# A change to a kernel

A Trainium2 kernel in raw Bass for eight cores. Each change is traced through the code before it is run; then its result is given, and at the end why.

## The inputs

From the reference program:

~~~python
D_MODEL = 1024
BATCH = 8
SEQ = 4096
DEPTH = 2
EPS = 1e-6
N_BRANCH = 4
BRANCH_WIDTH = D_MODEL // 2
GRID_W = 64
FNET_GROUPS = 4
FNET_GROUP_DIM = BRANCH_WIDTH // FNET_GROUPS
NAT_HEADS = 8
NAT_HEAD_DIM = BRANCH_WIDTH // NAT_HEADS
WIN_ROWS = 8
WIN_COLS = 16
CONV_WIDTH = 31
CONV_PAD = CONV_WIDTH // 2
CHUNK = 128
SGU_GROUPS = 4
SGU_GROUP_DIM = BRANCH_WIDTH // SGU_GROUPS
W_ = BRANCH_WIDTH
IN_SPLITS = (W_, 4 * W_, 6 * W_, 8 * W_, 12 * W_)
IN_COLS = 12 * W_ + N_BRANCH * D_MODEL
def setup_inputs(seed: int = 0) -> dict:
    key = jax.random.key(seed)
    ks = jax.random.split(key, 16)
    f32 = jnp.float32
    L, D, W = DEPTH, D_MODEL, BRANCH_WIDTH
    return {
        "x": jax.random.normal(ks[0], (BATCH, SEQ, D), f32),
        "norm_g": 1.0 + 0.02 * jax.random.normal(ks[1], (L, D), f32),
        "w_in": jax.random.normal(ks[2], (L, D, IN_COLS), f32) * D ** -0.5,
        "nat_rpb": 0.02 * jax.random.normal(ks[3], (L, NAT_HEADS, 2 * WIN_ROWS - 1, 2 * WIN_COLS - 1), f32),
        "conv_w": jax.random.normal(ks[4], (L, CONV_WIDTH, W), f32) * CONV_WIDTH ** -0.5,
        "conv_b": 0.01 * jax.random.normal(ks[5], (L, W), f32),
        "conv_ln_g": 1.0 + 0.02 * jax.random.normal(ks[6], (L, W), f32),
        "conv_ln_b": 0.01 * jax.random.normal(ks[7], (L, W), f32),
        "sgu_ln_g": 1.0 + 0.02 * jax.random.normal(ks[8], (L, W), f32),
        "sgu_ln_b": 0.01 * jax.random.normal(ks[9], (L, W), f32),
        "sgu_w": jax.random.normal(ks[10], (L, SGU_GROUPS, CHUNK, CHUNK), f32) * CHUNK ** -0.5,
        "sgu_b": 1.0 + 0.02 * jax.random.normal(ks[11], (L, SGU_GROUPS, CHUNK), f32),
        "w_branch": jax.random.normal(ks[12], (L, N_BRANCH, W, D), f32) * W ** -0.5,
        "w_out": jax.random.normal(ks[13], (L, D, D), f32) * D ** -0.5,
        "final_g": 1.0 + 0.02 * jax.random.normal(ks[14], (D,), f32),
    }
~~~

## The kernel

This version passes the check below. Parts that the changes do not touch are left out, as marked.

~~~python
import contextlib
import numpy as np
import ml_dtypes
import concourse.bass as bass
import concourse.mybir as mybir
from concourse.bass_utils import run_bass_kernel_spmd
F32 = mybir.dt.float32
BF16 = mybir.dt.bfloat16
AF = mybir.ActivationFunctionType
ALU = mybir.AluOpType
NPBF = ml_dtypes.bfloat16
T = 4096
D = 1024
W = 512
L = 2
EPS = 1e-6
def host_consts():
    c = {}
    c["ident"] = np.eye(128, dtype=np.float32).astype(NPBF)
    m = np.arange(128)
    ang = 2 * np.pi * np.outer(m, m) / 128.0
    s128 = 1.0 / np.sqrt(128.0)
# ... lines 23 to 25 left out
    C, S = np.cos(phi) / 8.0, np.sin(phi) / 8.0
# ... lines 27 to 44 left out
def conv_taps(w):
    w = np.concatenate([w, np.zeros((L, 1, W), np.float32)], axis=1)
    w = w.reshape(L, 8, 4, 16, 32).transpose(0, 2, 4, 1, 3)
    return np.ascontiguousarray(w).reshape(L, 128, 128)
# ... lines 49 to 54 left out
        for at, r0, k_row0, nrow in ((0, 24, 20, 16), (512, 0, 0, 12), (896, 56, 52, 12)):
# ... lines 56 to 66 left out
    def __init__(self, first=None):
        self.first = first
        self.n = {}
        self.count = {}
        self.place = {}
    def tick(self, name, key, by=1):
        self.n[name] = self.n.get(name, 0) + by
        self.count[name, key] = self.n[name]
        return by
    def frees(self, name, key, bank_key, by=1):
        self.tick(name, key, by)
        self.place["freed", bank_key] = (name, self.n[name])
        return by
    def at(self, name, key):
        return 1 if self.first is None else self.first.count[name, key]
    def freed(self, bank_key):
        return (None, 0) if self.first is None else self.first.place["freed", bank_key]
    def put_bank(self, key, b):
        self.place["bank", key] = b
    def bank(self, key):
        return 0 if self.first is None else self.first.place["bank", key]
def write(book):
    nc = bass.Bass("TRN2", target_bir_lowering=False)
    def din(name, shape, dt=F32):
        return nc.dram_tensor(name, list(shape), dt, kind="ExternalInput")
# ... lines 92 to 110 left out
    out_t = nc.dram_tensor("out", [T, D], F32, kind="ExternalOutput")
    def scratch(name, shape, dt=BF16):
        return nc.dram_tensor(name, list(shape), dt, kind="Internal")
# ... lines 114 to 124 left out
    NBF = 103 * 1024
    SB = stack.enter_context(nc.sbuf_tensor("sb", [128, NBF], BF16))
    SBF = SB.bitcast(F32)
    PSH = [stack.enter_context(nc.psum_tensor("ps%d" % i, [128, 512], F32)) for i in range(8)]
    PS = [p[:] for p in PSH]
    PSB = [p.bitcast(BF16)[:] for p in PSH]
    class Arena:
        def __init__(self, base=0):
            self.off = base
        def bf(self, n):
            o = self.off
            self.off += (n + 31) // 32 * 32
            assert self.off <= NBF, self.off
            return SB[:, o:o + n]
        def f32(self, n):
            o = self.off
            self.off += (2 * n + 31) // 32 * 32
            assert self.off <= NBF, self.off
            return SBF[:, o // 2:o // 2 + n]
# ... lines 144 to 148 left out
    neghalf = A0.f32(4)
# ... lines 150 to 152 left out
    BASE = A0.off
    TOPW = NBF - 16 * D
# ... lines 155 to 161 left out
    SH = A1.off
# ... lines 163 to 185 left out
    XW = 540
# ... lines 187 to 234 left out
    TILES = [(hp, j, c) for hp in range(4) for j in range(8) for c in range(4)]
    KEY_COL = (0, 8, 24, 32)
    KIND = (0, 1, 1, 2)
    def by_tile(out, src):
        return (out.rearrange("p (c r w) -> p r c w", c=4, r=8), src.rearrange("p (r c w) -> p r c w", c=4, r=8))
    def key_groups(j):
        return range(max(2 * j - 1, 0), min(2 * j + 3, 16))
    def table_part(j):
        return (1, 512) if j == 0 else (2, 896) if j == 7 else (0, 0)
# ... lines 244 to 251 left out
    sq7s = [A7.f32(D) for _ in range(2)]
    tns = [[A7.bf(512) for _ in range(4)] for _ in range(2)]
    assert A7.off <= SH
    xt7 = [A7.f32(D) for _ in range(4)]
# ... lines 256 to 258 left out
    fg_bc = A7.f32(D)
    ms7s = [A7.f32(1) for _ in range(2)]
    rs7s = [A7.f32(1) for _ in range(2)]
    assert A7.off <= TOPW
    made = {}
    class Sems:
        def __getitem__(self, name):
            if name not in made:
                made[name] = stack.enter_context(nc.semaphore(name))
            return made[name]
    S = Sems()
    tick, frees, at = book.tick, book.frees, book.at
    PHASES = 3
    xsrc = [x_in, x1_d]
    xdst = [x1_d, out_t]
    def bs512(blk):
        return slice(blk * 512, (blk + 1) * 512)
    CHUNKS = [("gateA", 8), ("gate", 10)]
    ORDER = [0, 4, 5, 6, 7, 8, 10, 11, 1, 2, 3, 9] + [12 + c for c in range(8)]
    POS = {idx: p for p, idx in enumerate(ORDER)}
    DST = {1: (qT_d, 0), 2: (kT_d, 0), 3: (vtok_d, 0), 4: (hc_d, 0), 6: (uT_d, 0), 7: (vn_d, 0), 8: (ys_d, 0),
           9: (gu_d, 0), 10: (gu_d, 512), 11: (gu_d, 1024)}
    DST.update({12 + c: (thm_d, 512 * c) for c in range(8)})
    W_COLS = [0, 512, 1024, 1536, 2048, 2560, 3072, 3584] + [4096 + 512 * n for n in range(12)]
    STAGED = [4, 6, 8, 10, 11, 1, 2, 9] + [12 + c for c in range(8)]
    FRONT = []
# ... lines 285 to 291 left out
    MIX = []
# ... lines 293 to 307 left out
    def stage_slot(idx, g):
        return (STAGED.index(idx) * 4 + g) % 2
    def stage_prev(l, idx, g):
        n = STAGED.index(idx) * 4 + g - 2
        return (l, STAGED[n // 4], n % 4) if n >= 0 else None
    def stage1_blocks(grp):
        return ([grp - 1] if grp >= 1 else []) + ([7] if grp == 7 else [])
    def evac_by(kind, idx, g, blk):
        return "dve" if blk % 2 == 0 else "act"
    with nc.Block() as block:
        @block.tensor
        def _(e):
# ... lines 320 to 322 left out
            def bank(key, b=None, of=8):
                if b is None:
                    b = turn[0] % of
                    turn[0] = (b + 1) % of
                if holder[b] is not None:
                    name, v = book.freed(holder[b])
                    if name:
                        e.wait_ge(S[name], v)
                holder[b] = key
                book.put_bank(key, b)
                return b
            def side_bank(key):
                side[0] = (side[0] + 1) % 4
                return bank(key, 4 + side[0])
            def phase_end(p):
                e.drain().then_inc(S["phase_over"], 1)
                e.wait_ge(S["phase_over"], 5 * (p + 1))
            def zrows(l, idx, i):
                b = bank(("z", l, idx, 0, i), of=4)
                for k in range(8):
                    ins = e.matmul(PS[b], lhsT=hT[:, k, i * 128:(i + 1) * 128], rhs=wbuf[POS[idx] % 2][:, k, :],
                                   start=(k == 0), stop=(k == 7))
                ins.then_inc(S["projected"], tick("projected", (l, idx, 0, i)))
            def zgroup(l, idx, g, blk, of=4):
                b = bank(("z", l, idx, g, blk), of=of)
                wv, c0 = wbuf[POS[idx] % 2], g * 128
                if idx in (4, 5):
                    wv, c0 = wbuf[POS[4 + g // 2] % 2], (idx - 4) * 256 + g % 2 * 128
                for k in range(8):
                    ins = e.matmul(PS[b], lhsT=wv[:, k, c0:c0 + 128],
                                   rhs=hT[:, k, bs512(blk)], start=(k == 0), stop=(k == 7))
                ins.then_inc(S["projected"], tick("projected", (l, idx, g, blk)))
            e.wait_ge(S["const_loaded"], 16 * 2)
            for l in range(L):
# ... lines 357 to 435 left out
                def proj():
                    for idx in (11, 1, 2, 3, 9):
                        wn = "weights_loaded%d" % (POS[idx] % 2)
                        e.wait_ge(S[wn], at(wn, (l, idx)))
                        for n in range(32):
                            if idx == 3:
                                zrows(l, idx, n)
                            else:
                                zgroup(l, idx, n // 8, n % 8, 4)
                            yield
                def conv():
                    e.wait_ge(S["taps_built"], at("taps_built", l))
                    for blk in range(10):
                        for g in range(4):
# ... lines 450 to 461 left out
                            if blk < 8:
# ... lines 463 to 465 left out
                                for m in range(8):
                                    for q in range(4):
                                        G = 4 * g + q
# ... lines 469 to 495 left out
                def logits():
                    for n in range(256):
                        idx = 12 + n // 32
                        if n % 32 == 0:
                            wn = "weights_loaded%d" % (POS[idx] % 2)
                            e.wait_ge(S[wn], at(wn, (l, idx)))
                        zgroup(l, idx, n % 32 // 8, n % 8, 4)
                        yield
# ... lines 504 to 564 left out
                def outproj(blk):
                    mT = mTs[blk % 2]
                    e.wait_ge(S["merged"], at("merged", (l, blk, 7)))
                    e.wait_ge(S["out_weights_loaded"], 16 * (l + 1))
                    for tt in range(4):
                        for hf in range(2):
                            b = bank(("o", l, blk, tt, hf))
                            for kd in range(8):
                                ins = e.matmul(PS[b], lhsT=mT[:, kd, tt * 128:(tt + 1) * 128],
                                               rhs=wo[:, kd, hf * 512:(hf + 1) * 512], start=(kd == 0), stop=(kd == 7))
                            ins.then_inc(S["out_projected"], tick("out_projected", (l, blk, tt, hf)))
# ... lines 576 to 594 left out
        def _(e):
            def phase_end(p):
                e.drain().then_inc(S["phase_over"], 1)
                e.wait_ge(S["phase_over"], 5 * (p + 1))
            e.wait_ge(S["const_loaded"], 16 * 2)
            e.wait_ge(S["eps_set"], 1)
            for l in range(L):
                P0 = l * PHASES
                def squares(grp):
                    for i in range(grp * 4, grp * 4 + 4):
                        e.wait_ge(S["x_loaded%d" % (i % 8)], at("x_loaded%d" % (i % 8), (l, i)))
                        if i % 4 == 0 and grp >= 2:
                            e.wait_ge(S["mean_square"], at("mean_square", (l, grp - 2)))
                        if i >= 4:
                            e.wait_ge(S["x_squared"], at("x_squared", (l, i - 4)))
                        e.activation(out=sqj[i % 4], in_=xt[i % 8], func=AF.Square,
                                     accum_out=ms[grp % 2][:, i % 4:i % 4 + 1]).then_inc(S["x_squared"], tick("x_squared", (l, i)))
# ... lines 612 to 679 left out
                def gate(idx, t0):
                    for n in range(32):
                        t = t0 + n
                        key = ("z", l, idx, n // 8, n % 8)
                        e.wait_ge(S["tanh_used"], at("tanh_used", (l, t - 2)))
                        e.wait_ge(S["projected"], at("projected", key[1:]))
                        e.activation(out=thb_[t % 2], in_=PS[book.bank(key)], func=AF.Tanh, scale=0.5).then_inc(
                            S["tanh_done"], tick("tanh_done", (l, t)))
                        yield
                def proj():
                    yield from gate(11, 96)
                    for idx in (1, 2):
                        for n in range(32):
# ... lines 693 to 696 left out
                            if blk % 2 == 1:
# ... lines 698 to 700 left out
                                if idx == 1:
                                    out, src = by_tile(out, src)
                                e.activation(out=out, in_=src, func=AF.Copy, scale=(0.125 if idx == 1 else 1.0)).then_inc(
                                    S["stage_by_act"], frees("stage_by_act", key[1:], key))
                            yield
                    for i in range(32):
                        if i % 2 == 1:
                            v = i % 4
                            e.wait_ge(S["projected"], at("projected", (l, 3, 0, i)))
                            e.wait_ge(S["v_stored%d" % v], at("v_stored%d" % v, (l, 3, i - 4) if i >= 4 else (l, 7, 28 + i)))
                            e.activation(out=vst[v], in_=PS[book.bank(("z", l, 3, 0, i))], func=AF.Copy).then_inc(
                                S["v_by_act"], frees("v_by_act", (l, i), ("z", l, 3, 0, i)))
                        yield
                    yield from gate(9, 128)
                def conv():
                    e.wait_ge(S["conv_gains"], at("conv_gains", (l, 3)))
                    for blk in range(10):
                        for s in range(4):
                            if blk < 8:
# ... lines 720 to 724 left out
                                e.activation(out=cxbs[blk % 2][:, s, :], in_=PS[book.bank(("c", l, blk, s))], func=AF.Identity,
                                             scale=0.5, bias=cv[s][:, 0:1]).then_inc(
                                    S["conv_out"], frees("conv_out", (l, blk, s), ("c", l, blk, s)))
                            if s == 2 and 1 <= blk <= 8:
                                e.wait_ge(S["conv_var"], at("conv_var", (l, blk - 1)))
                                e.activation(out=var5, in_=var5, func=AF.Ln, bias=eps_t).then_inc(
                                    S["conv_var_log"], tick("conv_var_log", (l, blk - 1)))
                                e.wait_ge(S["conv_var_log"], at("conv_var_log", (l, blk - 1)))
                                if blk >= 2:
                                    e.wait_ge(S["conv_normed"], at("conv_normed", (l, blk - 2, 3)))
                                e.activation(out=rstd5, in_=var5, func=AF.Exp, scale=-0.5).then_inc(
                                    S["conv_rstd"], tick("conv_rstd", (l, blk - 1)))
                            if s < 2 and blk >= 2:
                                for g in (2 * s, 2 * s + 1):
# ... lines 739 to 741 left out
                                    e.activation(out=th5s[g], in_=t5s[g], func=AF.Tanh, scale=hg[g], bias=hbv[g])
                                    e.activation(out=y5s[g], in_=t5s[g], func=AF.Identity, scale=hg[g], bias=hbv[g]).then_inc(
                                        S["conv_act"], tick("conv_act", (l, blk - 2, g)))
                            yield
# ... lines 746 to 750 left out
                def logits():
                    for n in range(256):
                        idx, g, blk = 12 + n // 32, n % 32 // 8, n % 8
                        sb_ = stage_slot(idx, g)
                        if blk == 0:
                            e.wait_ge(S["stage_stored%d" % sb_], at("stage_stored%d" % sb_, stage_prev(l, idx, g)))
                        key = ("z", l, idx, g, blk)
                        e.wait_ge(S["projected"], at("projected", key[1:]))
                        e.activation(out=stage[sb_][:, bs512(blk)], in_=PS[book.bank(key)], func=AF.Tanh, scale=0.5).then_inc(
                            S["stage_by_act"], frees("stage_by_act", key[1:], key))
                        yield
                def attention():
                    for s in range(131):
                        if s < 128:
# ... lines 765 to 770 left out
                            for h in range(2):
                                e.wait_ge(S["row_maximum"], at("row_maximum", (l, s, h)))
                                e.activation(out=Ps[s % 3][h][:, 0:nk], in_=PS[book.bank(("qk", l, s, h))][:, 0:nk], func=AF.Exp,
                                             bias=negmax[s % 2][:, h:h + 1], accum_out=sums[s % 2][:, h:h + 1]).then_inc(
                                    S["probs"], frees("probs", (l, s, h), ("qk", l, s, h)))
                        yield
                parts = {"logits": logits(), "attention": attention()}
                for part in MIX2:
                    if part in parts:
                        next(parts[part], None)
                def load_ys(blk):
                    ysn = "ys_loaded%d" % (blk % 2)
                    if blk >= 2:
                        e.wait_ge(S["branch_projected"], at("branch_projected", (l, blk - 2, 7, 3)))
                    for hf in range(2):
                        e.dma_start(out=ysbs[blk % 2][:, hf * 8:(hf + 1) * 8, :],
                                    in_=ys_d.ap()[hf * 1024:(hf + 1) * 1024, bs512(blk)].rearrange("(j p) t -> p j t", p=128)
                                    ).then_inc(S[ysn], tick(ysn, (l, blk, hf), 16))
                def outproj(blk):
                    for tt in range(4):
                        i = blk * 4 + tt
                        b2 = i % 2
                        if l == L - 1:
                            e.wait_ge(S["out_tile"], at("out_tile", (l, i, 1)))
                            if i >= 2:
                                e.wait_ge(S["out_mean_square"], at("out_mean_square", i - 2))
                            e.activation(out=sq7s[b2], in_=xt7[i % 4], func=AF.Square).then_inc(
                                S["out_squared"], tick("out_squared", i))
                            e.wait_ge(S["out_normed"], at("out_normed", i))
                        else:
                            e.wait_ge(S["out_tile"], at("out_tile", (l, i, 1)))
                        on = "out_stored%d" % (i % 4)
                        e.dma_start(out=xdst[l].ap()[i * 128:(i + 1) * 128, :], in_=xt7[i % 4]).then_inc(
                            S[on], tick(on, (l, i), 16))
                for blk in range(8):
                    if blk + 1 < 8:
                        load_ys(blk + 1)
                    if blk > 0:
                        outproj(blk - 1)
                outproj(7)
                if l == L - 1:
                    phase_end(P0 + 3)
        @block.vector
        def _(e):
            def phase_end(p):
                e.drain().then_inc(S["phase_over"], 1)
                e.wait_ge(S["phase_over"], 5 * (p + 1))
            e.memset(zeros, 0.0).then_inc(S["zeros_set"], 1)
            e.memset(eps_t, EPS).then_inc(S["eps_set"], 1)
            e.wait_ge(S["const_loaded"], 16 * 2)
            for l in range(L):
                P0 = l * PHASES
                e.wait_ge(S["norm_gain_loaded"], 16 * (l + 1))
                def scale(grp):
                    e.wait_ge(S["rstd"], at("rstd", (l, grp)))
                    for i in range(grp * 4, grp * 4 + 4):
                        if i >= 8:
                            e.wait_ge(S["h_turned"], at("h_turned", (l, i - 8)))
                        e.scalar_tensor_tensor(out=hb[i % 8], in0=xt[i % 8], scalar=rstd[grp % 2][:, i % 4:i % 4 + 1], in1=g_bc,
                                               op0=ALU.mult, op1=ALU.mult).then_inc(S["h_scaled"], tick("h_scaled", (l, i)))
                scale(0)
                for grp in range(8):
# ... lines 833 to 846 left out
                def inputs():
                    for t in range(32):
# ... lines 849 to 857 left out
                        e.scalar_tensor_tensor(out=stage[sb_][:, bs512(blk)], in0=thb_[t % 2], scalar=1.0,
                                               in1=PS[book.bank(key)], op0=ALU.add, op1=ALU.mult).then_inc(
                            S["tanh_used"], frees("tanh_used", (l, t), key))
                        yield
# ... lines 862 to 872 left out
                    for i in range(33):
# ... lines 874 to 882 left out
                        if i >= 1:
# ... lines 884 to 887 left out
                            e.tensor_scalar(out=vst[v], in0=PS[book.bank(("z", l, 7, 0, i - 1))], scalar1=vmv[v][:, 0:1],
                                            scalar2=rs3s[v], op0=ALU.subtract, op1=ALU.mult).then_inc(
                                S["v_done"], frees("v_done", (l, i - 1), ("z", l, 7, 0, i - 1)))
                        if i < 31:
# ... lines 892 to 939 left out
                def gate(idx, t0):
                    for n in range(32):
                        t, g, blk = t0 + n, n // 8, n % 8
                        sb_ = stage_slot(idx, g)
                        if blk == 0:
                            e.wait_ge(S["stage_stored%d" % sb_], at("stage_stored%d" % sb_, stage_prev(l, idx, g)))
                        key = ("z", l, idx, g, blk)
                        e.wait_ge(S["tanh_done"], at("tanh_done", (l, t)))
                        e.scalar_tensor_tensor(out=stage[sb_][:, bs512(blk)], in0=thb_[t % 2], scalar=1.0, in1=PS[book.bank(key)],
                                               op0=ALU.add, op1=ALU.mult).then_inc(
                            S["tanh_used"], frees("tanh_used", (l, t), key))
                        yield
# ... lines 952 to 978 left out
                def conv():
                    for blk in range(10):
                        for s in range(4):
# ... lines 982 to 1004 left out
                            if s < 2 and blk >= 2:
# ... lines 1006 to 1011 left out
                                for g in (2 * s, 2 * s + 1):
                                    e.wait_ge(S["conv_swish"], at("conv_swish", (l, blk - 2, g)))
                                    e.tensor_tensor(out=gucs[q][:, g, :], in0=y5s[g], in1=gucs[q][:, g, :], op=ALU.mult).then_inc(
                                        S["conv_block"], tick("conv_block", (l, blk - 2, g)))
                            yield
                def gating():
# ... lines 1018 to 1021 left out
                    for g in range(4):
                        e.wait_ge(S["sgu_row_sum"], at("sgu_row_sum", (l, g)))
                        e.scalar_tensor_tensor(out=sbb[:, g, :], in0=PS[book.bank(("r", l, g))], scalar=lncol[:, 4 + g:5 + g],
                                               in1=sbb[:, g, :], op0=ALU.mult, op1=ALU.add).then_inc(
                            S["sgu_bias_built"], frees("sgu_bias_built", (l, g), ("r", l, g)))
                    yield
                    for blk in range(8):
                        for g in range(4):
# ... lines 1030 to 1032 left out
                            if (blk, g) >= (0, 2):
                                e.wait_ge(S["sgu_done"], at("sgu_done", (l, g - 2, blk) if g >= 2 else (l, g + 2, blk - 1)))
                            e.scalar_tensor_tensor(out=mx, in0=PS[book.bank(("m", l, g, blk))], scalar=lncol[:, g:g + 1],
                                                   in1=sbb[:, g, :], op0=ALU.mult, op1=ALU.add).then_inc(
                                S["sgu_biased"], frees("sgu_biased", (l, g, blk), ("m", l, g, blk)))
                            e.wait_ge(S["u_gated"], at("u_gated", (l, blk)))
                            e.wait_ge(S["sgu_biased"], at("sgu_biased", (l, g, blk)))
                            e.tensor_tensor(out=gub[blk % 2][:, g, :], in0=mx, in1=gub[blk % 2][:, g, :],
                                            op=ALU.mult).then_inc(S["sgu_done"], tick("sgu_done", (l, g, blk)))
                            yield
                parts = {"proj": proj(), "conv": conv(), "gating": gating()}
# ... lines 1044 to 1082 left out
                            ins.then_inc(S["attention_block"], frees("attention_block", (l, hp, j), ("y", l, hp, j)))
                        yield
                parts = {"attention": attention()}
                for part in MIX2:
                    if part in parts:
                        next(parts[part], None)
                if l == L - 1:
                    e.wait_ge(S["final_gain_loaded"], 16)
                def outproj(blk):
                    for tt in range(4):
                        i = blk * 4 + tt
                        b2 = i % 2
                        xo = xt7[i % 4]
                        e.wait_ge(S["x7_loaded%d" % (i % 4)], at("x7_loaded%d" % (i % 4), (l, i)))
                        for hf in range(2):
                            key = ("o", l, blk, tt, hf)
                            hs = slice(hf * 512, (hf + 1) * 512)
                            e.wait_ge(S["out_projected"], at("out_projected", key[1:]))
                            e.scalar_tensor_tensor(out=xo[:, hs], in0=PS[book.bank(key)], scalar=0.25, in1=xo[:, hs],
                                                   op0=ALU.mult, op1=ALU.add).then_inc(
                                S["out_tile"], frees("out_tile", (l, i, hf), key))
                        if l == L - 1:
                            e.wait_ge(S["out_squared"], at("out_squared", i))
                            e.tensor_scalar(out=sq7s[b2], in0=sq7s[b2], scalar1=1.0 / D, scalar2=EPS, op0=ALU.mult, op1=ALU.add,
                                            accum_out=ms7s[b2]).then_inc(S["out_mean_square"], tick("out_mean_square", i))
                            e.wait_ge(S["out_rstd"], at("out_rstd", i))
                            e.scalar_tensor_tensor(out=xo, in0=xo, scalar=rs7s[b2], in1=fg_bc, op0=ALU.mult,
                                                   op1=ALU.mult).then_inc(S["out_normed"], tick("out_normed", i))
                pc = 0
                for blk in range(8):
                    mT = mTs[blk % 2]
                    tname = "thm_loaded%d" % (blk % 2)
                    e.wait_ge(S[tname], at(tname, (l, blk, 3)))
                    for dg in range(8):
                        tn = tns[dg % 2]
                        if blk == 0 and dg == 4:
                            e.wait_ge(S["thm_rest_loaded"], 16 * (l + 1))
                        if blk == 0 and dg == 7:
                            e.wait_ge(S["thm_last_loaded"], 16 * (l + 1))
                        for n in range(4):
                            key = ("p", l, blk, dg, n)
                            e.wait_ge(S["branch_projected"], at("branch_projected", key[1:]))
                            e.scalar_tensor_tensor(out=tn[n], in0=thms[blk % 2][:, n * 8 + dg, :], scalar=1.0,
                                                   in1=PS[book.bank(key)], op0=ALU.add, op1=ALU.mult).then_inc(
                                S["branch_gated"], frees("branch_gated", (l, pc), key))
                            pc += 1
                        e.wait_ge(S["branch_gated"], at("branch_gated", (l, pc - 1)))
                        e.tensor_tensor(out=tn[2], in0=tn[2], in1=tn[3], op=ALU.add).then_inc(
                            S["pair_sum"], tick("pair_sum", (l, blk, dg, 1)))
                        e.tensor_tensor(out=tn[0], in0=tn[0], in1=tn[1], op=ALU.add).then_inc(
                            S["pair_sum"], tick("pair_sum", (l, blk, dg, 0)))
                        if dg == 0 and blk >= 2:
                            e.wait_ge(S["out_projected"], at("out_projected", (l, blk - 2, 3, 1)))
                        e.wait_ge(S["pair_sum"], at("pair_sum", (l, blk, dg, 0)))
                        e.tensor_tensor(out=mT[:, dg, :], in0=tn[0], in1=tn[2], op=ALU.add).then_inc(
                            S["merged"], tick("merged", (l, blk, dg)))
                        if dg == 3 and blk > 0:
# ... lines 1140 to 1144 left out
        def _(e):
            def phase_end(p):
                e.drain().then_inc(S["phase_over"], 1)
                e.wait_ge(S["phase_over"], 5 * (p + 1))
            def load_w(l, idx):
                wn = "weights_loaded%d" % (POS[idx] % 2)
                if idx in (4, 5):
                    for half in range(2):
                        c0 = W_COLS[4 + half] + (idx - 4) * 256
                        e.dma_start(out=wbuf[POS[idx] % 2][:, :, half * 256:half * 256 + 256],
                                    in_=win_in.ap()[l][:, c0:c0 + 256].rearrange("(k p) c -> p k c", p=128)).then_inc(
                            S[wn], tick(wn, (l, idx), 16))
                    return
                e.dma_start(out=wbuf[POS[idx] % 2], in_=win_in.ap()[l][:, W_COLS[idx]:W_COLS[idx] + 512].rearrange(
                    "(k p) c -> p k c", p=128)).then_inc(S[wn], tick(wn, (l, idx), 16))
            def chunk_end(l, idx):
                return (l, idx, 0, 31) if idx in (3, 7) else (l, idx, 3, 7)
            for l in range(L):
# ... lines 1163 to 1167 left out
                for grp in range(8):
# ... lines 1169 to 1171 left out
                    e.tensor_scalar(out=rstd[grp % 2], in0=ms[grp % 2], scalar1=1.0 / D, scalar2=EPS, op0=ALU.mult,
                                    op1=ALU.add).then_inc(S["mean_square"], tick("mean_square", (l, grp)))
                    e.wait_ge(S["mean_square"], at("mean_square", (l, grp)))
                    e.tensor_tensor(out=rstd[grp % 2], in0=rstd[grp % 2], in1=neghalf, op=ALU.pow).then_inc(
                        S["rstd"], tick("rstd", (l, grp)))
                phase_end(P0)
# ... lines 1178 to 1184 left out
                for i in range(32):
                    e.wait_ge(S["v_moments"], at("v_moments", (l, i)))
                    e.tensor_scalar(out=vve[i % 4], in0=vmv[i % 4][:, 1:2], scalar1=EPS, scalar2=None, op0=ALU.add).then_inc(
                        S["v_eps"], tick("v_eps", (l, i)))
                    e.wait_ge(S["v_eps"], at("v_eps", (l, i)))
                    if i >= 4:
                        e.wait_ge(S["v_done"], at("v_done", (l, i - 4)))
                    e.tensor_tensor(out=rs3s[i % 4], in0=vve[i % 4], in1=neghalf[:, 0:1], op=ALU.pow).then_inc(
                        S["v_rstd"], tick("v_rstd", (l, i)))
                e.wait_ge(S["projected"], at("projected", chunk_end(l, 7)))
# ... lines 1195 to 1198 left out
                def proj():
                    for n in range(160):
                        if n % 32 == 1:
                            p = 8 + n // 32
                            e.wait_ge(S["projected"], at("projected", chunk_end(l, ORDER[p - 2])))
                            load_w(l, ORDER[p])
                        yield
                def conv():
                    for blk in range(10):
                        for s in range(4):
# ... lines 1209 to 1215 left out
                            if s == 3 and blk < 8:
                                e.wait_ge(S["conv_out"], at("conv_out", (l, blk, 3)))
                                if blk >= 1:
                                    e.wait_ge(S["conv_square_sum"], at("conv_square_sum", (l, blk - 1)))
                                e.tensor_tensor(out=sqb, in0=cxbs[blk % 2], in1=cxbs[blk % 2], op=ALU.mult).then_inc(
                                    S["conv_squared"], tick("conv_squared", (l, blk)))
                            yield
                def gating():
                    yield
                    for blk in range(8):
                        q = blk % 2
                        e.wait_ge(S["u_loaded%d" % q], at("u_loaded%d" % q, (l, blk, 1)))
                        e.tensor_tensor(out=gub[q], in0=gub[q], in1=ub[q], op=ALU.mult).then_inc(
                            S["u_gated"], tick("u_gated", (l, blk)))
                        for g in range(4):
                            yield
# ... lines 1232 to 1235 left out
                def load_table(hp, part):
                    tn_ = "table_loaded%d" % part
                    a0, n = ((0, 512), (512, 384), (896, 384))[part]
                    e.dma_start(out=tab[:, :, a0:a0 + n], in_=tab_in.ap()[l, hp][:, :, a0:a0 + n]).then_inc(
                        S[tn_], tick(tn_, (l, hp), 16))
# ... lines 1241 to 1253 left out
                def attention():
                    for s in range(131):
                        if 1 <= s < 129:
# ... lines 1257 to 1259 left out
                            for h in range(2):
                                e.tensor_scalar(out=Ps[u % 3][h][:, 0:nk], in0=Ps[u % 3][h][:, 0:nk], scalar1=recs[u % 2][:, h:h + 1],
                                                scalar2=None, op0=ALU.mult).then_inc(
                                    S["probs_normed"], tick("probs_normed", (l, u, h)))
                        if s < 128:
# ... lines 1265 to 1276 left out
                def merge_loads():
                    yield
                    yield
                    yield
                    e.wait_ge(S["attended"], at("attended", (l, 127)))
                    e.wait_ge(S["attention_stored0"], at("attention_stored0", (l, 3, 2)))
                    e.wait_ge(S["attention_stored1"], at("attention_stored1", (l, 3, 3)))
                    e.dma_start(out=wo, in_=wout_in.ap()[l].rearrange("(j p) d -> p j d", p=128)).then_inc(
                        S["out_weights_loaded"], 16)
                    yield
                for part in (1, 0, 2):
                    load_table(0, part)
                parts = {"logits": logits(), "attention": attention(), "merge_loads": merge_loads()}
                for part in MIX2:
                    next(parts[part], None)
                if l < L - 1:
                    e.wait_ge(S["projected"], at("projected", chunk_end(l, 19)))
                    load_w(l + 1, 0)
                    e.wait_ge(S["merged"], at("merged", (l, 7, 7)))
                    load_w(l + 1, 4)
                if l == L - 1:
                    for i in range(32):
                        e.wait_ge(S["out_mean_square"], at("out_mean_square", i))
                        e.tensor_tensor(out=rs7s[i % 2], in0=ms7s[i % 2], in1=neghalf[:, 0:1], op=ALU.pow).then_inc(
                            S["out_rstd"], tick("out_rstd", i))
                if l == L - 1:
                    phase_end(P0 + 3)
        @block.sync
        def _(e):
            def phase_end(p):
                e.drain().then_inc(S["phase_over"], 1)
                e.wait_ge(S["phase_over"], 5 * (p + 1))
            def load_xn(l, i):
                xn = "x_loaded%d" % (i % 8)
                if i >= 8:
                    e.wait_ge(S["h_scaled"], at("h_scaled", (l, i - 8)))
                e.dma_start(out=xt[i % 8], in_=xsrc[l].ap()[i * 128:(i + 1) * 128, :]).then_inc(S[xn], tick(xn, (l, i), 16))
            for i in range(4):
                load_xn(0, i)
            for ap, src in ((ident, c_ident), (neghalf, c_neghalf)):
                e.dma_start(out=ap, in_=src.ap()).then_inc(S["const_loaded"], 16)
            e.dma_start(out=g_bc, in_=ng_in.ap()[0]).then_inc(S["norm_gain_loaded"], 16)
            for i in range(4, 8):
                load_xn(0, i)
            for ap, src in ((cs128, c_cs128), (f1, c_f1), (ones512, c_ones512), (dft, c_dft)):
                e.dma_start(out=ap, in_=src.ap()).then_inc(S["tables_loaded"], 16)
            e.wait_ge(S["zeros_set"], 1)
# ... lines 1324 to 1326 left out
            for l in range(L):
# ... lines 1328 to 1333 left out
                def load_conv(blk, shifts=range(4)):
                    xn = "conv_x_loaded%d" % (blk % 2)
                    if blk >= 2:
                        e.wait_ge(S["conv_sum"], at("conv_sum", (l, blk - 2, 3)))
                    for sh in shifts:
                        c0 = 16 + blk * 512 + sh - 15
                        e.dma_start(out=X4s[blk % 2][32 * sh:32 * sh + 32, :, :],
                                    in_=hc_d.ap()[:, c0:c0 + XW].rearrange("(g c) t -> c g t", c=32)).then_inc(
                            S[xn], tick(xn, (l, blk, sh), 16))
# ... lines 1343 to 1381 left out
                def stage_wait(idx):
                    for g in (2, 3):
                        sn = "stage_stored%d" % stage_slot(idx, g)
                        e.wait_ge(S[sn], at(sn, (l, idx, g)))
                def load_q(hp, qd):
                    qn = "q_loaded%d" % (qd % 2)
                    e.dma_start(out=qr[qd % 2], in_=qT_d.ap()[hp * 128:(hp + 1) * 128, qd * 1024:(qd + 1) * 1024]).then_inc(
                        S[qn], tick(qn, (l, hp, qd), 16))
                def load_gate_b(hp, qd):
                    gn = "gate_b_loaded%d" % (qd % 2)
                    e.dma_start(out=gr[qd % 2], in_=gu_d.ap()[hp * 128:(hp + 1) * 128, qd * 1024:(qd + 1) * 1024]).then_inc(
                        S[gn], tick(gn, (l, hp, qd), 16))
                def load_k(hp, qd):
                    kn = "k_loaded%d" % qd
                    e.dma_start(out=kT[:, qd * 1024:(qd + 1) * 1024], in_=kT_d.ap()[hp * 128:(hp + 1) * 128,
                                                                                    qd * 1024:(qd + 1) * 1024]).then_inc(
                        S[kn], tick(kn, (l, hp, qd), 16))
                def load_v(hp, qd):
                    vn_ = "v_loaded%d" % qd
                    src = vtok_d.ap()[qd * 1024:(qd + 1) * 1024, hp * 128:(hp + 1) * 128].rearrange(
                        "(r a w) d -> a w r d", r=4, a=4)
                    for c in range(4):
                        for a in range(4):
                            e.dma_start(out=vw[32 * a:32 * a + 32, 4 * qd:4 * qd + 4, c, :],
                                        in_=src[a, KEY_COL[c]:KEY_COL[c] + 32]).then_inc(S[vn_], tick(vn_, (l, hp, qd, c), 16))
                def proj():
                    for idx in (11, 1, 2, 3, 9):
                        dst, row0 = DST[idx]
                        for n in range(32):
                            g, blk = n // 8, n % 8
                            if idx == 9 and n == 2:
                                for q in range(2):
                                    sn = "conv_stored%d" % q
                                    e.wait_ge(S[sn], at(sn, (l, 6 + q)))
                                stage_wait(2)
                                load_q(0, 0)
                                load_k(0, 0)
                                for v in range(4):
                                    e.wait_ge(S["v_stored%d" % v], at("v_stored%d" % v, (l, 3, 28 + v)))
                                load_v(0, 0)
                            if idx == 9 and n == 6:
                                load_k(0, 1)
                                load_v(0, 1)
                            if idx == 9 and n == 12:
                                sn = "stage_stored%d" % stage_slot(9, 0)
                                e.wait_ge(S[sn], at(sn, (l, 9, 0)))
                                load_gate_b(0, 0)
                            if idx == 3:
                                if n % 2 == 0:
                                    e.wait_ge(S["v_by_dve"], at("v_by_dve", (l, n)))
                                else:
                                    e.wait_ge(S["v_by_act"], at("v_by_act", (l, n)))
                                vn_ = "v_stored%d" % (n % 4)
                                e.dma_start(out=dst.ap()[n * 128:(n + 1) * 128, :], in_=vst[n % 4]).then_inc(
                                    S[vn_], tick(vn_, (l, idx, n), 16))
                            elif blk == 7:
                                if idx in (9, 11):
                                    e.wait_ge(S["tanh_used"], at("tanh_used", (l, (128 if idx == 9 else 96) + n)))
                                else:
                                    e.wait_ge(S["stage_by_dve"], at("stage_by_dve", (l, idx, g, 6)))
                                    e.wait_ge(S["stage_by_act"], at("stage_by_act", (l, idx, g, 7)))
                                sn = "stage_stored%d" % stage_slot(idx, g)
                                e.dma_start(out=dst.ap()[row0 + g * 128:row0 + (g + 1) * 128, :], in_=stage[stage_slot(idx, g)]).then_inc(
                                    S[sn], tick(sn, (l, idx, g), 16))
                            yield
                def load_gate(blk):
                    q = blk % 2
                    gn, sn = "gate_c_loaded%d" % q, "conv_stored%d" % q
                    if blk >= 2:
                        e.wait_ge(S[sn], at(sn, (l, blk - 2)))
                    e.dma_start(out=gucs[q], in_=gu_d.ap()[W:2 * W, bs512(blk)].rearrange("(g c) t -> c g t", c=128)).then_inc(
                        S[gn], tick(gn, (l, blk), 16))
# ... lines 1454 to 1493 left out
                def gating():
                    yield
                    for blk in range(9):
                        for g in range(4):
                            if g == 0 and blk >= 1:
                                sn = "sgu_stored%d" % ((blk - 1) % 2)
                                e.wait_ge(S["sgu_done"], at("sgu_done", (l, 3, blk - 1)))
                                e.dma_start(out=ys_d.ap()[3 * W:4 * W, bs512(blk - 1)].rearrange("(g c) t -> c g t", c=128),
                                            in_=gub[(blk - 1) % 2]).then_inc(S[sn], tick(sn, (l, blk - 1), 16))
                            if g == 1 and 1 <= blk <= 6:
                                load_gating(blk + 1)
                            yield
# ... lines 1506 to 1509 left out
                def logits():
                    for n in range(256):
                        idx, g, blk = 12 + n // 32, n % 32 // 8, n % 8
                        if blk == 7:
                            dst, row0 = DST[idx]
                            e.wait_ge(S["stage_by_act"], at("stage_by_act", (l, idx, g, 7)))
                            sn = "stage_stored%d" % stage_slot(idx, g)
                            e.dma_start(out=dst.ap()[row0 + g * 128:row0 + (g + 1) * 128, :], in_=stage[stage_slot(idx, g)]).then_inc(
                                S[sn], tick(sn, (l, idx, g), 16))
                        yield
# ... lines 1520 to 1565 left out
                def load_thm(blk, sem, key, j0, j1):
                    e.dma_start(out=thms[blk % 2][:, j0:j1, :], in_=thm_d.ap()[j0 * 128:j1 * 128, bs512(blk)].rearrange(
                        "(j p) t -> p j t", p=128)).then_inc(S[sem], tick(sem, key, 16))
# ... lines 1569 to 1601 left out
                def load_x(i):
                    b4 = i % 4
                    xn = "x7_loaded%d" % b4
                    if i >= 4:
                        e.wait_ge(S["out_stored%d" % b4], at("out_stored%d" % b4, (l, i - 4)))
                    e.dma_start(out=xt7[b4], in_=xsrc[l].ap()[i * 128:(i + 1) * 128, :]).then_inc(S[xn], tick(xn, (l, i), 16))
# ... lines 1608 to 1628 left out
def build():
    _, counted = write(Book())
    nc, _ = write(Book(counted))
    return nc
_CONSTS = None
def make_in_maps(inputs):
    global _CONSTS
    if _CONSTS is None:
        _CONSTS = host_consts()
# ... lines 1638 to 1664 left out
def kernel(**inputs):
    nc = build()
    res = run_bass_kernel_spmd(nc, make_in_maps(inputs), core_ids=list(range(8)))
    return np.stack([np.asarray(r["out"], dtype=np.float32) for r in res.results], axis=0)
~~~

## The check

Each version is built for the chip and then run in the instruction-level simulator with its race detector on. The run must end, and the outputs must be finite and agree with the reference within bounds. A version can fail by a data race, a semaphore race, a deadlock, NaN or inf, wrong values, a read of memory that it has not written, or a refusal by the build. The simulator fills memory that was never written with NaN and refuses most reads of bytes that still belong to an earlier tile. The race detector takes semaphore waits and drains, with what follows from them, as order. Queue order serves between TensorE's matmuls and transposes, except in the row-tile case below; on another engine it does not order a compute instruction's write after an earlier compute instruction's read, whatever the distance. It also counts as data races, when nothing orders them, two engines on one PSUM bank and 32-partition quadrant, reads included; two matmuls from different row tiles of one tiling mode into one bank and quadrant; and two Pool instructions in which different Q7 cores both read or both write the same 16 partitions, the cores being counted from each operand's start partition. A wait on an engine's compute instruction covers its earlier compute instructions. Most reads of SBUF or PSUM bytes last written under another tensor's name are refused, padding included.

## Change 1, to the kernel above

~~~diff
--- before.py
+++ after.py
@@ -793,10 +793,12 @@
                         if l == L - 1:
                             e.wait_ge(S["out_tile"], at("out_tile", (l, i, 1)))
                             if i >= 2:
+                                e.wait_ge(S["out_squared"], at("out_squared", i - 2))
                                 e.wait_ge(S["out_mean_square"], at("out_mean_square", i - 2))
-                            e.activation(out=sq7s[b2], in_=xt7[i % 4], func=AF.Square).then_inc(
+                            e.activation(out=sq7s[b2], in_=xt7[i % 4], func=AF.Square, accum_out=ms7s[b2]).then_inc(
                                 S["out_squared"], tick("out_squared", i))
-                            e.wait_ge(S["out_normed"], at("out_normed", i))
+                            done = "out_normed" if i < 28 else "last_normed"
+                            e.wait_ge(S[done], at(done, i))
                         else:
                             e.wait_ge(S["out_tile"], at("out_tile", (l, i, 1)))
                         on = "out_stored%d" % (i % 4)
@@ -1101,13 +1103,10 @@
                             e.scalar_tensor_tensor(out=xo[:, hs], in0=PS[book.bank(key)], scalar=0.25, in1=xo[:, hs],
                                                    op0=ALU.mult, op1=ALU.add).then_inc(
                                 S["out_tile"], frees("out_tile", (l, i, hf), key))
-                        if l == L - 1:
-                            e.wait_ge(S["out_squared"], at("out_squared", i))
-                            e.tensor_scalar(out=sq7s[b2], in0=sq7s[b2], scalar1=1.0 / D, scalar2=EPS, op0=ALU.mult, op1=ALU.add,
-                                            accum_out=ms7s[b2]).then_inc(S["out_mean_square"], tick("out_mean_square", i))
+                        if i >= 28 and l == L - 1:
                             e.wait_ge(S["out_rstd"], at("out_rstd", i))
                             e.scalar_tensor_tensor(out=xo, in0=xo, scalar=rs7s[b2], in1=fg_bc, op0=ALU.mult,
-                                                   op1=ALU.mult).then_inc(S["out_normed"], tick("out_normed", i))
+                                                   op1=ALU.mult).then_inc(S["last_normed"], tick("last_normed", i))
                 pc = 0
                 for blk in range(8):
                     mT = mTs[blk % 2]
@@ -1295,10 +1294,23 @@
                     e.wait_ge(S["merged"], at("merged", (l, 7, 7)))
                     load_w(l + 1, 4)
                 if l == L - 1:
+                    e.wait_ge(S["final_gain_loaded"], 16)
                     for i in range(32):
+                        b2 = i % 2
+                        e.wait_ge(S["out_squared"], at("out_squared", i))
+                        if i >= 30:
+                            e.wait_ge(S["last_normed"], at("last_normed", i - 2))
+                        elif i >= 2:
+                            e.wait_ge(S["out_normed"], at("out_normed", i - 2))
+                        e.tensor_scalar(out=rs7s[b2], in0=ms7s[b2], scalar1=1.0 / D, scalar2=EPS, op0=ALU.mult, op1=ALU.add
+                                        ).then_inc(S["out_mean_square"], tick("out_mean_square", i))
                         e.wait_ge(S["out_mean_square"], at("out_mean_square", i))
-                        e.tensor_tensor(out=rs7s[i % 2], in0=ms7s[i % 2], in1=neghalf[:, 0:1], op=ALU.pow).then_inc(
+                        e.tensor_tensor(out=rs7s[b2], in0=rs7s[b2], in1=neghalf[:, 0:1], op=ALU.pow).then_inc(
                             S["out_rstd"], tick("out_rstd", i))
+                        if i < 28:
+                            e.wait_ge(S["out_rstd"], at("out_rstd", i))
+                            e.scalar_tensor_tensor(out=xt7[i % 4], in0=xt7[i % 4], scalar=rs7s[b2], in1=fg_bc, op0=ALU.mult,
+                                                   op1=ALU.mult).then_inc(S["out_normed"], tick("out_normed", i))
                 if l == L - 1:
                     phase_end(P0 + 3)
         @block.sync
@@ -1409,7 +1421,7 @@
                         dst, row0 = DST[idx]
                         for n in range(32):
                             g, blk = n // 8, n % 8
-                            if idx == 9 and n == 2:
+                            if idx == 9 and n == 20:
                                 for q in range(2):
                                     sn = "conv_stored%d" % q
                                     e.wait_ge(S[sn], at(sn, (l, 6 + q)))
@@ -1418,11 +1430,12 @@
                                 load_k(0, 0)
                                 for v in range(4):
                                     e.wait_ge(S["v_stored%d" % v], at("v_stored%d" % v, (l, 3, 28 + v)))
+                            if idx == 9 and n == 23:
                                 load_v(0, 0)
-                            if idx == 9 and n == 6:
+                            if idx == 9 and n == 26:
                                 load_k(0, 1)
                                 load_v(0, 1)
-                            if idx == 9 and n == 12:
+                            if idx == 9 and n == 29:
                                 sn = "stage_stored%d" % stage_slot(9, 0)
                                 e.wait_ge(S[sn], at(sn, (l, 9, 0)))
                                 load_gate_b(0, 0)
~~~

### Trace

1. The diff, hunk by hunk.
- ACT `outproj`, last layer: adds a wait on `out_squared` for i-2, makes the Square also write `accum_out=ms7s[b2]`, and waits on `out_normed` for i < 28 or `last_normed` for i >= 28.
- DVE `outproj`: removes the wait on `out_squared` and the reduction into `ms7s`. It keeps the final scaling for i >= 28 only, which ticks `last_normed`.
- Pool, last layer: waits on `final_gain_loaded`. Per i it builds `rs7s[b2]` from `ms7s[b2]`, raises it to the power in place, and for i < 28 scales `xt7[i % 4]` and ticks `out_normed`.
- Sync `proj`, idx 9: the first attention loads move from n = 2, 6, 12 to n = 20, 23, 26, 29, and `load_v(0, 0)` gets its own n = 23.

2. ACT at i = 0 waits `out_tile` for (1, 0, 1), so both halves of `xt7[0]` are final. It writes `sq7s[0]` and `ms7s[0]`, then ticks `out_squared` to 1. At i = 2 both buffers are reused. Does anything order those writes? The wait `at("out_squared", i - 2)` = 1 covers the earlier ACT write of both. The wait `at("out_mean_square", i - 2)` = 1 covers the Pool read of `ms7s[0]`. No engine reads `sq7s` now. At i = 31 the values are 30 and 30, both ticked for i = 29.

3. Is the value right? The accumulator output adds the fp32 results along the free dimension, as the Trainium skill's "ScalarE activation tables: per-element evaluation and per-set limits" states, so `ms7s` is the sum of 1024 squares. Pool forms sum * (1/D) + EPS and raises it to `neghalf`. That is the form already used in phase 0 with `ms`, `rstd` and `neghalf`. The Square uses no scale, and `out=sq7s[b2]` is fp32 of width D. The mean square and the root agree with an RMS norm.

4. Pool, first trips. At i = 0 it waits `out_squared` >= 1, writes `rs7s[0]` (`out_mean_square` 1), waits 1, writes `rs7s[0]` in place (`out_rstd` 1), waits 1, and scales `xt7[0]` (`out_normed` 1). i = 1 does the same with `rs7s[1]`. At i = 2, `rs7s[0]` is rewritten: its last reader is the Pool scaling at i = 0, and the `elif` waits `out_normed` >= 1. The write after read is closed by a semaphore, not by queue order. Every producer-consumer pair on Pool has a wait, so the skill's warning that consecutive Pool instructions are no barrier does not bite. All operands cover the same 128 partitions.

5. Pool around the switch. At i = 27 it scales `xt7[3]` and `out_normed` becomes 28. At i = 28 the last reader of `rs7s[0]` is Pool's i = 26; the wait is `out_normed` for 26, value 27. At i = 29 it is value 28. At i = 30 the reader was DVE at i = 28; the wait is `last_normed` for 28, value 1. At i = 31 it is value 2. Each reuse names the right engine.

6. Can the tail deadlock? DVE at i = 28 writes both halves of `xt7[0]`, then waits `out_rstd` = 29. Pool needs `out_squared` = 29. ACT needs `out_tile` for 28, which has ticked, and must have passed i = 27, which needs `out_normed` = 28 from Pool, a tick that precedes Pool's i = 28. Then DVE scales and `last_normed` becomes 1; ACT stores and goes to 29. Pool's i = 30 needs `last_normed` 1, already given before DVE reaches 30. No cycle there.

7. Can the earlier trips deadlock? DVE for i < 28 now waits only on `x7_loaded` and `out_projected`. A load of i + 4 waits `out_stored` for i, which ACT issues after `out_normed` for i from Pool. Pool needs only `out_squared` for i and its own past. `final_gain_loaded` was already awaited by DVE before its merge loop, so its load does not depend on a later DVE step. The Pool loop follows the same earlier Pool code as before.

8. The shared `xt7`. For i < 28 its accesses are DMA in, DVE writes, the ACT read in Square, the Pool read and write, and DMA out. Pool waits `out_squared`, and ACT had waited `out_tile`, so both come earlier. ACT waits `out_normed` before `dma_start`. The next fill waits `out_stored`. For i >= 28 DVE waits `out_rstd`, which follows `out_squared`, so the ACT read is done before DVE overwrites `xo`. `fg_bc` is read on Pool after its own wait for 16.

9. Bytes used earlier by other phases: ACT is now first writer of `ms7s`, where DVE was. Does ACT know enough? Its write follows `out_tile` for (1, 0, 1), which carries everything DVE had reached just before its old write. Pool's first `rs7s` write follows `out_squared` for 0, hence the same history. The removed DVE waits guarded `sq7s` and `rs7s`; the next DVE write of `xo` is held by `x7_loaded`.

10. Legality. Pool operands are all SBUF: `xt7`, `rs7s`, `fg_bc`, `ms7s`, `neghalf`; no PSUM is touched. Pool already runs `tensor_scalar` with a pointer scalar (`recs`). `scalar_tensor_tensor` appears on DVE in the printed lines, while its use on Pool is new. The Trainium skill does not say whether Pool takes it. This stays a residual doubt rather than a finding. No buffer grows, and one semaphore name is added.

11. Sync, the moved loads. proj for idx 9 goes n = 0 to 31, so n = 20, 23, 26 and 29 are all reached, in the old relative order. The waits on `conv_stored` for blocks 6 and 7 come later than before, so whatever feeds them has been issued at least as early in the queue. The conv and gating parts and the mix order are partly left out, but a later place adds no earlier demand.

12. Can a delayed wait be met by other increments? `stage_wait(2)` at n = 20 asks slot 0 for (l, 2, 2) (26 % 2) and slot 1 for (l, 2, 3). By then (l, 9, 0) went out on slot 0 at n = 7 and (l, 9, 1) on slot 1 at n = 15. Two DMAs in flight on one semaphore would blur the count. The DVE gate at blk 0 of g = 0 waits `stage_prev`, that is (l, 2, 2), before writing `stage`, and sync waits `tanh_used` for n = 7 before that store. So (l, 2, 2) had landed in full; slot 1 goes alike.

13. At n = 29 the wait is `stage_stored0` for (l, 9, 0), while (l, 9, 2) was issued at n = 23. DVE at g = 2 blk 0 waits `stage_prev` = (l, 9, 0), and the store at n = 23 waits `tanh_used` for 128 + 23. The awaited value was therefore complete before the later increments began. `load_gate_b(0, 0)` reads `gu_d` rows 0 to 127, exactly the rows of (l, 9, 0).

14. At n = 23 `load_v(0, 0)` reads `vtok_d` rows stored under idx 3; the `v_stored` waits at n = 20 precede it in the same queue. Rows 0 to 1023 come from stores i < 8, covered by the four waits for 28 to 31, since each slot's store waits on its predecessor through `v_stored`. n = 26 needs rows up to 2047, covered by the same waits. `k_loaded`, `q_loaded` and `v_loaded` ticks keep their order.

15. Weighing. No race, cycle or wrong value follows from the printed lines. The riskiest new access is Pool's rewrite of `rs7s[b2]` at i = 30 after a DVE reader, closed by `e.wait_ge(S["last_normed"], at("last_normed", i - 2))`. The residue is the Pool form of `scalar_tensor_tensor` and the left-out parts. The forecast is that the version passes.

Verdict before the run: it passes the check (chance of passing: 86 in 100).

### Result

The version was refused by the build.

~~~text
ValueError: I-41442: Engine Pool is invalid for TensorScalarPtr instruction. Must be DVE. A scalar_tensor_tensor runs only on the Vector engine (DVE), and the compiler refuses the program. Use nc.vector.scalar_tensor_tensor
  line 1679, in kernel: nc = build()
  line 1643, in build: _, counted = write(Book())
  line 1143, in write: @block.gpsimd
  line 1312, in _: e.scalar_tensor_tensor(out=xt7[i % 4], in0=xt7[i % 4], scalar=rs7s[b2], in1=fg_bc, op0=ALU.mult,
~~~

## Trying a fix

The build refuses a TensorScalarPtr instruction on engine Pool: `scalar_tensor_tensor` runs only on the Vector engine. The call is the one change 1 adds in the gpsimd block, `e.scalar_tensor_tensor(out=xt7[i % 4], in0=xt7[i % 4], scalar=rs7s[b2], in1=fg_bc, ...)`, traced to line 1312 and reached at i = 0 of the last layer while `write(Book())` records the first pass. Step 10 left this form as a doubt. A repair has to keep the normalisation for i < 28 off DVE, since moving it back there would undo the change. Pool already runs `tensor_scalar` with a pointer scalar (`recs`) and `tensor_tensor`. The product splits into those two, with a semaphore wait between them because the second reads the tile the first writes. No other printed Pool line has this form.

~~~diff
--- before.py
+++ after.py
@@ -1310,6 +1310,9 @@
                         if i < 28:
                             e.wait_ge(S["out_rstd"], at("out_rstd", i))
-                            e.scalar_tensor_tensor(out=xt7[i % 4], in0=xt7[i % 4], scalar=rs7s[b2], in1=fg_bc, op0=ALU.mult,
-                                                   op1=ALU.mult).then_inc(S["out_normed"], tick("out_normed", i))
+                            e.tensor_scalar(out=xt7[i % 4], in0=xt7[i % 4], scalar1=rs7s[b2], scalar2=None, op0=ALU.mult).then_inc(
+                                S["out_rstd"], tick("out_rstd", ("scaled", i)))
+                            e.wait_ge(S["out_rstd"], at("out_rstd", ("scaled", i)))
+                            e.tensor_tensor(out=xt7[i % 4], in0=xt7[i % 4], in1=fg_bc, op=ALU.mult).then_inc(
+                                S["out_normed"], tick("out_normed", i))
                 if l == L - 1:
                     phase_end(P0 + 3)
~~~

Both new instructions are forms Pool already uses, and they keep the order of the two products. `out_rstd` now counts 2i + 1 for the root and 2i + 2 for the scaling while i < 28; DVE's waits for 28 to 31 become 57 to 60 through `at`, so no wait is short. `out_normed` still follows the last write, and no semaphore name is added. What remains is a fault in the moved loads or left-out lines that the refusal hid, which weighs little. Chance of passing: 88 in 100.

The patched version passed the check.

The run confirms that the split builds and that its waits hold in the simulator; the patched version was not run on a chip. The patch cures the fault: Pool keeps the scaling for i < 28, as two instructions with the wait that their read after write needs. It gives up the fused form and no part of the change. The sums 57 to 60 for `out_rstd` agree with the code.

## Why change 1 failed

The rule that decides the case comes from the message: a `scalar_tensor_tensor` runs on the Vector engine alone, whatever its operands and waits. The build tests this as it writes each instruction, so buffer contents and semaphore values play no part. Before the change the final scaling stood in the `@block.vector` function, as every printed `scalar_tensor_tensor` did, and that placement kept it legal.

On a chip nothing happens, because the refusal leaves no program to load.

On a chip. The build refuses this version, so no program exists and nothing reaches a chip.

The trace in hindsight. Step 10 went wrong. It noted that "its use on Pool is new" and kept the point as "a residual doubt rather than a finding", so legality on Pool was left open and weighed lightly. The printed kernel does not state the rule, but it shows a pattern: its Pool compute uses only `tensor_scalar` and `tensor_tensor`, with `recs` applied by `tensor_scalar`. That `tensor_scalar` takes a pointer scalar on Pool says nothing for the fused operation.

Step 15 repeats the error: it ranks the `rs7s[b2]` rewrite above the new instruction and forecasts a pass. The refused version never ran, but the patched version keeps the accesses and waits that steps 2 to 9 argue from, apart from the split scaling and its extra `out_rstd` counts, and its pass agrees with them.

To carry over. When a change moves an operation into another engine's function, check that the new engine accepts that exact instruction before tracing its waits; `scalar_tensor_tensor` is refused on Pool, where `tensor_tensor` and `tensor_scalar` are used.
